# A change to a kernel

A Trainium2 kernel in Tile for eight cores. Each change is traced through the code before it is run; then its result is given, and at the end why.

## The inputs

From the reference program:

~~~python
D_MODEL = 1024
BATCH = 1
SEQ = 256
DEPTH = 2
GRID_W = 64
CTX_LEN = 256
EPS = 1e-6
N_HEADS = 8
Q_LORA = 384
KV_LORA = 256
QK_NOPE = 64
QK_ROPE = 32
V_HEAD = 64
ROPE_BASE = 10000.0
Q_BLOCK = 128
ATTN_SCALE = (QK_NOPE + QK_ROPE) ** -0.5
HY_WIDTH = 512
HY_EMB = 17
HY_FILTER_HIDDEN = 64
HY_DECAY_MIN = -math.log(1e-2) / 1.5
HY_DECAY_MAX = -math.log(1e-2) / 0.3
D_FF = 2816
N_EXPERTS = 8
TOP_K = 2
N_DENSE = (DEPTH + 1) // 2
N_MOE = DEPTH // 2
KV_START = Q_LORA
HY_START = KV_START + KV_LORA + QK_ROPE
GATE_START = HY_START + 3 * HY_WIDTH
IN_COLS = GATE_START + 2 * D_MODEL
kernel_name = 'hybrid_mla_hyena_moe_dit_trunk'
~~~

The reference program's inputs, by name, type and shape, before any split over the cores:

~~~text
x: bfloat16 [1, 256, 1024]
c: bfloat16 [1, 1024]
ctx: bfloat16 [1, 256, 1024]
c_ctx: bfloat16 [1024]
w_mod: bfloat16 [2, 1024, 6144]
b_mod: bfloat16 [2, 6144]
norm1_g: bfloat16 [2, 1024]
norm2_g: bfloat16 [2, 1024]
w_in: bfloat16 [2, 1024, 4256]
q_norm_g: bfloat16 [2, 384]
kv_norm_g: bfloat16 [2, 256]
w_uq: bfloat16 [2, 384, 768]
w_uk: bfloat16 [2, 256, 512]
w_uv: bfloat16 [2, 256, 512]
hy_short_w: bfloat16 [2, 3, 1536]
hy_short_b: bfloat16 [2, 1536]
hy_w1: bfloat16 [2, 17, 64]
hy_b1: bfloat16 [2, 64]
hy_w2: bfloat16 [2, 64, 64]
hy_b2: bfloat16 [2, 64]
hy_w3: bfloat16 [2, 64, 1024]
hy_freq: bfloat16 [2, 64]
hy_decay: bfloat16 [2, 2, 512]
hy_bias: bfloat16 [2, 512]
w_br_attn: bfloat16 [2, 512, 1024]
w_br_hy: bfloat16 [2, 512, 1024]
w_out: bfloat16 [2, 1024, 1024]
ffn_w_gate: bfloat16 [1, 1024, 2816]
ffn_w_up: bfloat16 [1, 1024, 2816]
ffn_w_down: bfloat16 [1, 2816, 1024]
moe_router: bfloat16 [1, 1024, 8]
moe_w_gate: bfloat16 [1, 8, 1024, 2816]
moe_w_up: bfloat16 [1, 8, 1024, 2816]
moe_w_down: bfloat16 [1, 8, 2816, 1024]
final_g: bfloat16 [1024]
~~~

## The kernel

This version passes the check below. Parts that the changes do not touch are left out, as marked.

~~~python
import math
import numpy as np
import concourse.bass as bass
from concourse import mybir
BF = mybir.dt.bfloat16
F16 = mybir.dt.float16
F32 = mybir.dt.float32
U32 = mybir.dt.uint32
ACT = mybir.ActivationFunctionType
ALU = mybir.AluOpType
AX = mybir.AxisListType
CORES = ("core_a", "core_b", "hbm")
GROUPS = [list(range(8))]
EPS = 1e-6
D = 1024
def input_shard_spec():
    return {
        "x": (None, CORES, None),
        "ctx": (None, CORES, None),
        "w_uq": (None, None, CORES),
        "w_uk": (None, None, CORES),
        "w_uv": (None, None, CORES),
# ... lines 23 to 31 left out
def _tables():
# ... lines 33 to 56 left out
    col = np.tile(np.arange(64, dtype=f32), 4)
# ... lines 58 to 66 left out
    krow = np.zeros((8, 64, 64), f32)
# ... lines 68 to 100 left out
    t["iota"] = np.tile(np.arange(256, dtype=f32)[None, :], (128, 1))
    t["eye8"] = np.eye(8, dtype=f32)
    return t
def kernel(tc, ins, outs):
    nc = tc.nc
    T = {k: nc.inline_tensor(v, name="tab_" + k) for k, v in _tables().items()}
    spid = nc.sync.partition_id()
    V, S, G, PE = nc.vector, nc.scalar, nc.gpsimd, nc.tensor
    ds = bass.ds
    import contextlib
    stack = contextlib.ExitStack()
    with stack:
        P = stack.enter_context(tc.sbuf_pool(name="p1", bufs=1))
        P2 = stack.enter_context(tc.sbuf_pool(name="p2", bufs=2))
        PS = stack.enter_context(tc.psum_pool(name="psmm", bufs=6))
        PT = stack.enter_context(tc.psum_pool(name="pstr", bufs=2))
        def sb(name, shape, dt=F32, tag=None, pool=P):
            return pool.tile(shape, dt, name=name, tag=tag or name)
        def mm_ps(name, shape=(128, 512)):
            return PS.tile(list(shape), F32, name=name, tag="mm")
        def tr_ps(name, shape, dt=F16):
            return PT.tile(list(shape), dt, name=name, tag="tr")
        adma = nc.scalar.dma_start
        hold = [None]
        def after(ins):
            hold[0] = ins.ins
        def dma(out, in_):
            d = nc.sync.dma_start(out=out, in_=in_)
            if hold[0] is not None:
                tc.add_manual_dep(d.ins, hold[0].name,
                                  mybir.DependencyInfo(mybir.DependencyClass.Sync, mybir.DependencyReason.DATA),
                                  reason="bulk load behind the exchange")
            return d
        rows = sb("rows", [64, 128], BF)
        rowb = sb("rowb", [32, 128], BF)
        adma(out=rows[0:8, :], in_=ins["c"].rearrange("o (k p) -> (o k) p", p=128))
        adma(out=rows[8:16, :], in_=ins["c_ctx"].rearrange("(k p) -> k p", p=128))
        dma(out=rows[16:28, :],
            in_=ins["b_mod"].rearrange("l (j n) -> (l j) n", j=6)[:, ds(spid * 128, 128)])
        id16 = sb("id16", [128, 128], F16)
        adma(out=id16[:], in_=T["ident"][:, :])
        adma(out=rows[28:44, :], in_=ins["norm1_g"].rearrange("l (k p) -> (l k) p", p=128))
        x2 = sb("x2", [128, 512])
        x2b = sb("x2b", [128, 512], BF, tag="tB")
        for s, nm in ((0, "x"), (1, "ctx")):
            for h in range(2):
                adma(out=x2b[h * 64 + s * 32:h * 64 + s * 32 + 32, :],
                     in_=ins[nm][0][:, h * 512:(h + 1) * 512])
        k32 = sb("k32", [128, 392], F32)
        adma(out=k32[:], in_=T["pk32"][:, :])
        adma(out=rowb[0:16, :], in_=ins["norm2_g"].rearrange("l (k p) -> (l k) p", p=128))
        adma(out=rowb[16:22, :], in_=ins["q_norm_g"].rearrange("l (k p) -> (l k) p", p=128))
        adma(out=rowb[22:26, :], in_=ins["kv_norm_g"].rearrange("l (k p) -> (l k) p", p=128))
        ident = id16[:]
        wmods, wlats, whgs, wuqs, wuks, wuvs, wbrs, wouts = {}, {}, {}, {}, {}, {}, {}, {}
        def load_wmod(l, js):
            if l not in wmods:
                wmods[l] = sb("wmod%d" % l, [128, 6, 8, 128], BF, tag="wmod")
            wv = ins["w_mod"][l].rearrange("(k p) n -> p k n", p=128)
            for j in js:
                dma(out=wmods[l][:, j, :, :], in_=wv[:, :, ds(spid * 128 + j * 1024, 128)])
        def load_win(l):
            wv = ins["w_in"][l].rearrange("(k p) n -> p k n", p=128)
            wl = sb("wlat%d" % l, [128, 8, 672], BF, tag="wlat")
            wlats[l] = wl
            return [lambda kk=kk: dma(out=wl[:, kk:kk + 2, :], in_=wv[:, kk:kk + 2, 0:672]) for kk in range(0, 8, 2)]
        def load_whg(l):
            wv = ins["w_in"][l].rearrange("(k p) n -> p k n", p=128)
            wh = sb("whg%d" % l, [128, 8, 448], BF, tag="whg")
            for g in range(3):
                dma(out=wh[:, :, g * 64:(g + 1) * 64],
                    in_=wv[:, :, ds(spid * 64 + 672 + g * 512, 64)])
            for g in range(2):
                dma(out=wh[:, :, 192 + g * 128:192 + (g + 1) * 128],
                    in_=wv[:, :, ds(spid * 128 + 2208 + g * 1024, 128)])
            whgs[l] = wh
        def load_attn(l):
            a = sb("wuqr%d" % l, [128, 3, 96], BF, tag="wuqr")
            dma(out=a[:], in_=ins["w_uq"][l].rearrange("(k p) n -> p k n", p=128))
            b = sb("wukvr%d" % l, [128, 2, 2, 64], BF, tag="wukvr")
            dma(out=b[:, 0], in_=ins["w_uk"][l].rearrange("(k p) n -> p k n", p=128))
            dma(out=b[:, 1], in_=ins["w_uv"][l].rearrange("(k p) n -> p k n", p=128))
            wuqs[l], wuks[l] = a, b
        def load_out(l):
            wb = sb("wbr%d" % l, [128, 8, 128], BF, tag="wbr")
            dma(out=wb[0:64], in_=ins["w_br_attn"][l].rearrange("(r p) n -> p r n", p=64))
            dma(out=wb[64:128], in_=ins["w_br_hy"][l].rearrange("(r p) n -> p r n", p=64))
            wbrs[l] = wb
            wo = sb("wout%d" % l, [128, 8, 1024], BF, tag="wout")
            wv = ins["w_out"][l].rearrange("(k p) n -> p k n", p=128)
            wouts[l] = wo
            return [lambda kk=kk: dma(out=wo[:, kk:kk + 1, :], in_=wv[:, kk:kk + 1, :]) for kk in range(8)]
        load_wmod(0, (1, 0))
        wl0 = load_win(0)
        wl0[0]()
        wl0[1]()
        hp = sb("hp", [64, 8], BF)
        hw1 = sb("hw1", [17, 2, 64], BF)
        hw2 = sb("hw2", [64, 2, 64], BF)
        hw3 = sb("hw3", [64, 2, 2, 64], BF)
        hdec = sb("hdec", [128, 2, 2, 64], BF)
        hbias = sb("hbias", [128, 2, 64], BF)
        hsw = sb("hsw", [8, 3, 64], BF)
        adma(out=hw1[:], in_=ins["hy_w1"].rearrange("l k n -> k l n"))
        adma(out=hw2[:], in_=ins["hy_w2"].rearrange("l k n -> k l n"))
        for i, nm in enumerate(("hy_b1", "hy_b2", "hy_freq")):
            G.dma_start(out=hp[:, 2 * i:2 * i + 2], in_=ins[nm].rearrange("l k -> k l"),
                        allow_slow_non_contiguous=True)
        zf = sb("zf", [17, 256], F32)
        adma(out=zf[:], in_=T["zfeat"][:, :])
        for l in range(2):
            dma(out=hw3[:, l], in_=ins["hy_w3"][l].rearrange("k (f c) -> k f c", f=2)[:, :, ds(spid * 64, 64)])
            dma(out=hdec[:, l], in_=ins["hy_decay"][l][:, ds(spid * 64, 64)].partition_broadcast(128))
            dma(out=hbias[:, l], in_=ins["hy_bias"][l][ds(spid * 64, 64)].partition_broadcast(128))
        dma(out=hsw[0:6], in_=ins["hy_short_w"].rearrange("l j (g c) -> (l j) g c", g=3)[:, :, ds(spid * 64, 64)])
        dma(out=hsw[6:8], in_=ins["hy_short_b"].rearrange("l (g c) -> l g c", g=3)[:, :, ds(spid * 64, 64)])
        krow = sb("krow", [128, 64], F32)
        dma(out=krow[64:128, :], in_=T["krow"][:, :, :].rearrange("c a b -> (c a) b")[ds(spid * 64, 64), :])
        k16 = sb("k16", [128, 672], F16)
        dftm = sb("dftm", [128, 2, 512], F16)
        idftm = sb("idftm", [128, 4, 256], F16)
        ropeq = sb("ropeq", [128, 256], F32)
        bgrow = sb("bgrow", [1, 2, 2, 128], BF)
# ... lines 224 to 229 left out
        rtr = sb("rtr", [128, 8, 8], BF)
        fing = sb("fing", [128, 256], BF)
        def load_hyena_consts():
            dma(out=dftm[:], in_=T["dft"][:, :, :])
            dma(out=idftm[:], in_=T["idft"][:, :, :])
        def load_ffn():
            for kk in range(0, 8, 4):
                dma(out=fg[:, kk:kk + 4, 0:352], in_=fgv[:, kk:kk + 4, :])
                dma(out=fg[:, kk:kk + 4, 352:704], in_=fuv[:, kk:kk + 4, :])
        def load_ffn_down():
            for i in range(2):
                dma(out=fd[:, i, :], in_=ins["ffn_w_down"][0][i * 128:(i + 1) * 128, :])
            dma(out=fd[0:96, 2, :], in_=ins["ffn_w_down"][0][256:352, :])
        def load_moe_small():
            dma(out=iota[:], in_=T["iota"][:, :])
            dma(out=selc[:], in_=T["eye8"][:, :].rearrange("a b -> (a b)")[ds(spid * 8, 8)].partition_broadcast(128))
            dma(out=rtr[:], in_=ins["moe_router"][0].rearrange("(k p) e -> p k e", p=128))
            for q in range(4):
                dma(out=fing[q * 32:(q + 1) * 32, :], in_=ins["final_g"][q * 256:(q + 1) * 256].partition_broadcast(32))
        moe_q = []
        def moe_load(n):
            for _ in range(n):
                if moe_q:
                    moe_q.pop(0)()
        prm = sb("prm", [128, 44], F32)
        prb = sb("prb", [128, 26], F32)
        pst = tr_ps("prm_ps", [128, 72], BF)
        ident_b = sb("ident_b", [128, 128], BF)
        V.tensor_copy(ident_b[:], ident)
        PE.transpose(pst[:, 0:44], rows[0:44, :], ident_b[0:44, 0:44])
        V.tensor_copy(prm[:], pst[:, 0:44])
        silc = sb("silc", [128, 8, 2], F16)
        S.activation(silc[:].rearrange("p k s -> p s k"),
                     pst[:, 0:16].rearrange("p (s k) -> p s k", s=2), ACT.Silu)
        psb = tr_ps("prb_ps", [128, 72], BF)
        PE.transpose(psb[:, 0:26], rowb[0:26, :], ident_b[0:26, 0:26])
        V.tensor_copy(prb[:], psb[:, 0:26])
        def n1g(l):
            return prm[:, 28 + l * 8:36 + l * 8]
        def n2g(l):
            return prb[:, l * 8:(l + 1) * 8]
        cw_vx = sb("cw_vx", [128, 8], F32)
        cw_x0 = sb("cw_x0", [64, 8], F32)
        def conv_params():
            pst = tr_ps("cw_ps", [128, 16], BF)
            PE.transpose(pst[:, 0:8], hsw[:].rearrange("a g c -> a (g c)")[:, 0:128], ident_b[0:8, 0:8])
            PE.transpose(pst[0:64, 8:16], hsw[:].rearrange("a g c -> a (g c)")[:, 128:192], ident_b[0:8, 0:8])
            V.tensor_copy(cw_vx[:], pst[:, 0:8])
            V.tensor_copy(cw_x0[:], pst[0:64, 8:16])
        modt, grow = {}, {}
        def send(cc, sem, out, in_, pattern, sizes=None, kind="repeat"):
            return cc.remote_dma_broadcast_einops(out, in_, remote_sem=sem, sizes=sizes, **{kind: pattern})
        def mod_cols(l, parts):
            js = [j for p_ in parts for j in ((0, 1), (3, 4))[p_]]
            ps = mm_ps("ad_ps", (128, 8))
            n = len(js)
            mine = sb("admine%d%d" % (l, parts[0]), [128, n, 2], F32)
            for i, j in enumerate(js):
                for k in range(8):
                    PE.matmul(ps[:, 2 * i:2 * i + 2], lhsT=wmods[l][:, j, k, :], rhs=silc[:, k, :],
                              start=(k == 0), stop=(k == 7))
            for i, j in enumerate(js):
                last = V.tensor_scalar(mine[:, i, :], ps[:, 2 * i:2 * i + 2],
                                       prm[:, 16 + l * 6 + j:17 + l * 6 + j],
                                       1.0 if i % 2 == 1 else 0.0, ALU.add, ALU.add)
            ev = sb("adall%d%d" % (l, parts[0]), [128, 8, 2 * n], F32)
            return mine[:].rearrange("p a b -> p (a b)"), ev, last
        def mod_use(l, parts, ev):
            evv = ev[:].rearrange("p k (a i s) -> p k a i s", a=len(parts), i=2)
            for a, part in enumerate(parts):
                A = sb("moda%d%d" % (l, part), [128, 8, 2], F32)
                g = n1g(l) if part == 0 else n2g(l)
                V.tensor_tensor(A[:], evv[:, :, a, 1, :], g.unsqueeze(2).to_broadcast([128, 8, 2]), ALU.mult)
                modt[l, part] = (A, evv[:, :, a])
        def mod_rows(l):
            ps = mm_ps("gr_ps", (2, 256))
            ones2 = k16[0:1, 448:450]
            for i, j in enumerate((2, 5)):
                for k in range(8):
                    PE.matmul(ps[:, i * 128:(i + 1) * 128], lhsT=silc[:, k, :], rhs=wmods[l][:, j, k, :],
                              start=(k == 0), stop=False)
                PE.matmul(ps[:, i * 128:(i + 1) * 128], lhsT=ones2, rhs=bgrow[0:1, l, i, :],
                          start=False, stop=True)
            mine = sb("grmine%d" % l, [2, 256], F16)
            V.tensor_copy(mine[:], ps[:])
            return mine, sb("grall", [2, 8, 256], F16, tag="mr4")
# ... lines 316 to 336 left out
        def allgather(out, in_, pattern, sizes=None):
            with tc.collective(replica_groups=GROUPS, shared_outs=[out], sems=1) as cc:
                (recv,) = cc.sems
                inc = cc.remote_dma_broadcast_einops(out, in_, remote_sem=recv, repeat=pattern, sizes=sizes)
                cc.wait_inc(recv, inc, acquire=[out])
        def alltoall(out, in_, pattern, sizes=None):
            with tc.collective(replica_groups=GROUPS, shared_outs=[out], sems=1) as cc:
                (recv,) = cc.sems
                inc = cc.remote_dma_broadcast_einops(out, in_, remote_sem=recv, rearrange=pattern, sizes=sizes)
                cc.wait_inc(recv, inc, acquire=[out])
        filt = {}
        hpf = sb("hpf", [64, 6], F32)
        V.tensor_copy(hpf[:], hp[:, 0:6])
        hw1f = sb("hw1f", [17, 2, 64], F32)
        V.tensor_copy(hw1f[:], hw1[:])
        hw2f = sb("hw2f", [64, 2, 64], F32)
        V.tensor_copy(hw2f[:], hw2[:])
        def sin_of(fb, src_ps, b, fr, nm):
            MAG = 12582912.0
            a = fb[0:64, 0:256]
            V.tensor_scalar(a, src_ps, b, fr, ALU.add, ALU.mult)
            n_ = fb[0:64, 256:512]
            V.tensor_scalar(n_, a, 1.0 / (2 * math.pi), MAG, ALU.mult, ALU.add)
            V.tensor_scalar(n_, n_, MAG, 2 * math.pi, ALU.subtract, ALU.mult)
            V.tensor_tensor(a, a, n_, ALU.subtract)
            V.tensor_scalar(a, a, math.pi, -math.pi, ALU.min, ALU.max)
            o = fb[0:64, 512 + 256 * nm:768 + 256 * nm]
            S.activation(o, a, ACT.Sin)
            return o
        def hyena_filter(l):
            fb = sb("fb%d" % l, [128, 2048], F32, tag="agB")
            ps = mm_ps("f1", (64, 256))
            PE.matmul(ps[:], lhsT=hw1f[:, l, :], rhs=zf[:], start=True, stop=True)
            h1 = sin_of(fb, ps[:], hpf[:, l:l + 1], hpf[:, 4 + l:5 + l], 0)
            ps = mm_ps("f2", (64, 256))
            PE.matmul(ps[:], lhsT=hw2f[:, l, :], rhs=h1, start=True, stop=True)
            h2 = sin_of(fb, ps[:], hpf[:, 2 + l:3 + l], hpf[:, 4 + l:5 + l], 1)
            w3 = fb[0:64, 1024:1152]
            V.tensor_copy(w3, hw3[:, l].rearrange("p a b -> p (a b)"))
            dabs = fb[:, 1152:1280]
            S.activation(dabs, hdec[:, l].rearrange("p a b -> p (a b)"), ACT.Abs)
            kk = fb[:, 1280:1536].rearrange("p (a b) -> p a b", a=2)
            for i in range(2):
                S.activation(kk[:, i, :], dabs, ACT.Exp, scale=k32[:, 387 + i:388 + i])
            ps = mm_ps("f3", (128, 256))
            for i in range(2):
                PE.matmul(ps[:, i * 128:(i + 1) * 128], lhsT=h2[:, i * 128:(i + 1) * 128], rhs=w3,
                          start=True, stop=True)
            V.tensor_tensor(fb[:, 1280:1536], fb[:, 1280:1536], ps[:], ALU.mult)
            V.memset(kk[0:1, 0, 64:128], 0.0)
            ka = fb[:, 1536:1792]
            S.activation(ka, fb[:, 1280:1536], ACT.Abs)
            ps = mm_ps("f4", (128, 128))
            for i in range(2):
                PE.matmul(ps[:], lhsT=k32[:, 256:384], rhs=ka[:, i * 128:(i + 1) * 128],
                          start=(i == 0), stop=(i == 1))
            rn = fb[:, 1792:1856]
            rn1 = fb[:, 1856:1984]
            V.tensor_copy(rn1, ps[:])
            V.tensor_tensor(rn, rn1[:, 0:64], rn1[:, 64:128], ALU.add)
            V.reciprocal(rn, rn)
            V.tensor_tensor(kk.rearrange("p i (f c) -> p (i f) c", f=2),
                            kk.rearrange("p i (f c) -> p (i f) c", f=2),
                            rn.unsqueeze(1).to_broadcast([128, 4, 64]), ALU.mult)
            sd = sb("sd", [128, 2, 2, 64], F16, tag="sd")
            kv = kk.rearrange("p i (f c) -> p i f c", f=2)
            V.tensor_tensor(sd[:, 0], kv[:, :, 0, :], kv[:, :, 1, :], ALU.add)
            V.tensor_tensor(sd[:, 1], kv[:, :, 0, :], kv[:, :, 1, :], ALU.subtract)
            ps = mm_ps("f5", (128, 320))
            for ft in range(4):
                for i in range(2):
                    PE.matmul(ps[:, ft * 64:(ft + 1) * 64], lhsT=dftm[:, i, ft * 128:(ft + 1) * 128],
                              rhs=sd[:, 0 if ft < 2 else 1, i, :], start=(i == 0), stop=(i == 1))
            for i in range(2):
                PE.matmul(ps[0:1, 256:320], lhsT=dftm[:, i, 256:257], rhs=sd[:, 0, i, :],
                          start=(i == 0), stop=(i == 1))
            p1 = sb("fp1_%d" % l, [128, 2, 64], F32)
            p2 = sb("fp2_%d" % l, [128, 2, 64], F32)
            p4 = sb("fp4_%d" % l, [128, 2, 64], F32)
            V.tensor_tensor(p1[:], ps[:, 0:128].rearrange("p (a c) -> p a c", a=2),
                            hbias[:, l].unsqueeze(1).to_broadcast([128, 2, 64]), ALU.add)
            V.tensor_copy(p2[:], ps[:, 128:256].rearrange("p (a c) -> p a c", a=2))
            V.memset(p2[0:1, 0, :], 0.0)
            V.tensor_copy(p4[:], p1[:])
            V.tensor_tensor(p4[0:1, 0, :], ps[0:1, 256:320], hbias[0:1, l], ALU.add)
            filt[l] = (p1, p2, p4)
        I32 = mybir.dt.int32
        def rsqrt4(src, eps, nm):
            w = sb("rq" + nm, [128, 8], F32, tag="rq", pool=P2)
            x, x4, y, t, z, t2, z2 = (w[:, i:i + 1] for i in range(7))
            V.tensor_scalar(x, src, eps, None, ALU.add)
            V.tensor_scalar(x4, src, eps, 0.25, ALU.add, ALU.mult)
            V.tensor_scalar(y.bitcast(I32), x.bitcast(I32), -0.5, float(0x5F3759DF), ALU.mult, ALU.add)
            V.scalar_tensor_tensor(t, y, x, y, ALU.mult, ALU.mult)
            V.scalar_tensor_tensor(z, t, -3.0, y, ALU.add, ALU.mult)
            V.scalar_tensor_tensor(t2, z, x4, z, ALU.mult, ALU.mult)
            V.scalar_tensor_tensor(z2, t2, -3.0, z, ALU.add, ALU.mult)
            return z2
        def row_rstd(xt, width, pair, nm):
            junk = sb("junk", [128, 512], BF, tag="tA")
            ss = sb("ss" + nm, [128, 1], F32)
            S.activation(junk[:, 0:width], xt, ACT.Square, accum_out=ss[:])
            ps = mm_ps("ss_ps", (128, 1))
            PE.matmul(ps[:], lhsT=pair, rhs=ss[:], start=True, stop=True)
            return rsqrt4(ps[:], D * EPS, nm)
        def norm_T(l, part, streams, nm):
            r = row_rstd(x2[:], 512, k32[:, 0:128], nm)
            xn = sb("xn", [128, 512], F16, tag="xn")
# ... lines 445 to 459 left out
        attw = {}
        def attn_weights(l):
            wq = sb("wqx%d" % l, [128, 3, 128], F16, tag="wqx")
            for j in range(3):
                g = prb[:, 16 + l * 3 + j:17 + l * 3 + j]
                V.tensor_scalar(wq[:, j, 0:96], wuqs[l][:, j, :], g, None, ALU.mult)
            V.tensor_copy(wq[:, :, 96:112], wq[:, :, 80:96])
            V.tensor_copy(wq[:, :, 112:128], wq[:, :, 64:80])
            wkv = sb("wkv%d" % l, [128, 2, 2, 64], F16, tag="wkv")
            for j in range(2):
                g = prb[:, 22 + l * 2 + j:23 + l * 2 + j]
                V.tensor_scalar(wkv[:, :, j, :], wuks[l][:, :, j, :], g, None, ALU.mult)
            attw[l] = (wq, wkv)
        def mixer(l, w):
            nq = 2 if l == 0 else 1
            TW = 64 if l == 0 else 32
            NT = 8 * TW
            W = nq * 256
            hT = sb("hT%d" % l, [128, 8, 8, TW], F16, tag="agA")
            LT = sb("LT%d" % l, [128, 8, 384], F16, tag="agL")
# ... lines 480 to 524 left out
            def proj(c0, m):
                ps = mm_ps("proj")
                for k in range(8):
                    PE.matmul(ps[0:m, 0:W], lhsT=wh[:, k, c0:c0 + m], rhs=hTv[:, k],
                              start=(k == 0), stop=(k == 7))
                return ps
# ... lines 531 to 543 left out
            OC = sb("OC%d" % l, [128, 8, W], F16, tag="agB")
# ... lines 545 to 553 left out
            for ft in range(4):
                for hf in range(2):
                    PE.matmul(fp[:, ft, 0:nq, :], lhsT=dftm[:, hf, ft * 128:(ft + 1) * 128],
                              rhs=zz[:, hf, 0:nq, :], start=(hf == 0), stop=(hf == 1))
            p1, p2, p4 = filt[l]
            YY = sb("YY", [128, 4, 2, 64], F16, tag="YY")
            ta = sb("ya", [128, 2, 2, 64], F32, tag="ya")
            tb = sb("yb", [128, 2, 2, 64], F32, tag="yb")
            tc_ = sb("yc", [128, 2, 2, 64], F32, tag="tA")
            def bc(p_):
                return p_[:].unsqueeze(2).to_broadcast([128, 2, nq, 64])
            fr, fi = fp[:, 0:2, 0:nq], fp[:, 2:4, 0:nq]
            V.tensor_tensor(ta[:, :, 0:nq], fr, bc(p1), ALU.mult)
            V.tensor_tensor(tb[:, :, 0:nq], fi, bc(p2), ALU.mult)
            V.tensor_tensor(tc_[:, :, 0:nq], fr, bc(p2), ALU.mult)
            G.tensor_tensor(YY[:, 0:2, 0:nq], ta[:, :, 0:nq], tb[:, :, 0:nq], ALU.subtract)
            td = sb("yd", [128, 2, 2, 64], F32, tag="sg")
            V.tensor_tensor(td[:, :, 0:nq], fi, bc(p4), ALU.mult)
            V.tensor_tensor(YY[:, 2:4, 0:nq], tc_[:, :, 0:nq], td[:, :, 0:nq], ALU.add)
            yp = mm_ps("yp", (64, 2, 256))
# ... lines 574 to 688 left out
        wgu = {}
        wdt = {}
        nxt = [0, 0]
        def queue_group(t_):
            g = nxt[0]
            nxt[0] += 1
            wgu[g] = t_
            for a, wv in ((0, wgv), (1, wuv_)):
                for kk in (0, 4):
                    moe_q.append(lambda a=a, wv=wv, kk=kk: dma(
                        out=t_[:, a, kk:kk + 4], in_=wv[:, kk:kk + 4, g * 256:(g + 1) * 256]))
        def queue_down(t_, n):
            for i in range(n):
                f = nxt[1]
                if f >= 22:
                    return
                nxt[1] += 1
                wdt[f] = t_[:, i * 1024:(i + 1) * 1024]
                moe_q.append(lambda f=f: dma(out=wdt[f], in_=wdv[:, f, :]))
        def gview(ap):
            return ap.rearrange("p (a k n) -> p a k n", a=2, k=8)
        mine, ev, last = mod_cols(0, (0,))
        V.tensor_copy(x2[:], x2b[:])
        allgather(ev[:], mine, "R p f -> S p R f")
        mod_use(0, (0,), ev)
        after(last)
        wl0[2]()
        wl0[3]()
        load_whg(0)
        conv_params()
        def l0_hT(i_):
            after(i_)
            load_attn(0)
            load_hyena_consts()
            dma(out=k16[:], in_=T["pk16"][:, :])
            dma(out=ropeq[:], in_=T["ropeq"][:, :])
        def l0_LT(i_):
            after(i_)
            load_wmod(0, (2, 3, 4, 5))
            for l in range(2):
                dma(out=bgrow[:, l], in_=ins["b_mod"][l:l + 1].rearrange("o (j n) -> o j n", j=6)[:, 2:6:3, ds(spid * 128, 128)])
            wo0.extend(load_out(0))
            hyena_filter(0)
            attn_weights(0)
        wo0 = []
        def l0_hy(i_):
            after(i_)
            for f in wo0[0:4]:
                f()
        def l0_att(i_):
            after(i_)
            for f in wo0[4:8]:
                f()
        def l0_mR(i_):
            after(i_)
            load_ffn()
            load_ffn_down()
        def l0_mod():
            a = mod_cols(0, (1,))
            b = mod_rows(0)
            return a, b
        def l0_moduse(m):
            mod_use(0, (1,), m[0][1])
            rows_use(0, m[1][1])
# ... lines 753 to 761 left out
        load_wmod(1, (1, 0, 2, 3, 4, 5))
        for f in load_win(1):
            f()
        load_whg(1)
        load_attn(1)
        wo1 = load_out(1)
        load_moe_small()
        for g in range(4):
            queue_group(gview(sb("wgu%d" % g, [128, 4096], BF)[:]))
        moe_load(6)
        act = sb("fact", [128, 3, 4, 8, 16], BF, tag="th")
        for ft in range(3):
            m = 128 if ft < 2 else 96
            pg = mm_ps("pg")
            pu = mm_ps("pu")
            for kh in range(2):
                for o_, ps in ((0, pg), (352, pu)):
                    for k in range(kh * 4, kh * 4 + 4):
                        PE.matmul(ps[0:m], lhsT=fg[:, k, o_ + ft * 128:o_ + ft * 128 + m], rhs=h2T[:, :, k, :],
                                  start=(k == 0), stop=(k == 7))
            sg = sb("sg", [128, 512], F32, tag="sg")
            S.activation(sg[0:m], pg[0:m], ACT.Silu)
            V.tensor_tensor(act[0:m, ft].rearrange("p i r t -> p r i t"),
                            sg[0:m].rearrange("p (r i t) -> p r i t", r=8, i=4),
                            pu[0:m].rearrange("p (r i t) -> p r i t", r=8, i=4), ALU.mult)
        y0 = sb("y0", [128, 4, 2, 512], BF, tag="y0")
        YR = sb("YR", [128, 4, 2, 512], BF, tag="agC")
        fo = mm_ps("fo")
        cc_ = tc.collective(replica_groups=GROUPS, shared_outs=[YR[:]], sems=2)
# ... lines 791 to 807 left out
        for f in wo1:
            f()
        moe_load(2)
        mine, ev, last = mod_cols(1, (0, 1))
        grm, gre = mod_rows(1)
        with tc.collective(replica_groups=GROUPS, shared_outs=[ev[:], gre[:]], sems=1) as cc:
            inc = send(cc, cc.sems[0], ev[:], mine, "R p f -> S p R f")
            inc += send(cc, cc.sems[0], gre[:], grm[:], "R p f -> S p R f")
            cc.wait_inc(cc.sems[0], inc, acquire=[ev[:], gre[:]])
        hyena_filter(1)
        attn_weights(1)
        for h in range(2):
            for i in range(4):
                PE.matmul(fo[h * 64:(h + 1) * 64, :], lhsT=k16[:, i * 64:64 + i * 64], rhs=YR[:, i, h, :],
                          start=(i == 0), stop=(i == 3), tile_position=(0, h * 64))
        tmp = sb("rtmp", [128, 512], F32, tag="tA")
        V.tensor_tensor(tmp[:], fo[:], grow[0][1][:], ALU.mult)
        V.tensor_tensor(x2[:], x2[:], tmp[:], ALU.add)
        mod_use(1, (0, 1), ev)
        rows_use(1, gre)
# ... lines 828 to 833 left out
        queue_down(sb("wd_ffnd", [128, 3072], BF, tag="ffnd")[:], 3)
        def l1_hT(i_):
            after(i_)
            moe_load(4)
        def l1_LT(i_):
            after(i_)
            moe_load(8)
            t_ = sb("wd_wlat", [128, 5120], BF, tag="wlat")
            queue_group(gview(t_[:, 0:4096]))
            queue_down(t_[:, 4096:5120], 1)
        def l1_hy(i_):
            after(i_)
            moe_load(8)
            for q in range(4):
                h = q // 2
                V.tensor_copy(x1[q * 32:(q + 1) * 32, :], x2[h * 64:h * 64 + 32, (q % 2) * 256:(q % 2 + 1) * 256])
        def l1_att(i_):
            after(i_)
            queue_down(sb("wd_whg", [128, 3072], BF, tag="whg")[:], 3)
            queue_group(gview(sb("wgu7", [128, 4096], BF, tag="agA")[:]))
            queue_group(gview(sb("wgu9", [128, 4096], BF, tag="y0")[:]))
            moe_load(6)
        def l1_mR(i_):
            after(i_)
            moe_load(6)
# ... lines 859 to 864 left out
        XA = sb("XA", [128, 2, 1024], F16, tag="mr4")
        CM = sb("CM", [128, 2, 8], F32)
# ... lines 867 to 933 left out
        yo = [sb("yo0", [128, 2, 512], BF, tag="idftm"), sb("yo1", [128, 2, 512], BF, tag="x2")]
        def moe_hidden(s0, n, nm):
            oh = sb("oh", [128, 2, 96], F16, tag="oh")
            ohw = sb("ohw", [128, 2, 96], F16, tag="ohw")
# ... lines 938 to 966 left out
            return ohT, ma
        def moe_down(ohT, ma, n, h, add):
            ys = sb("ys", [128, 1024], F16, tag="dftm")
            hsl = slice(h * 512, (h + 1) * 512)
            ps = mm_ps("md")
            for f in range(22):
                PE.matmul(ps[0:n], lhsT=ma[:, f, 0:n], rhs=wdt[f][:, hsl], start=(f == 0), stop=(f == 21))
            S.activation(ys[0:n, hsl], ps[0:n], ACT.Copy)
            for i in range(2):
                ps = mm_ps("mo")
                PE.matmul(ps[:], lhsT=ohT[0:n, i, :], rhs=ys[0:n, hsl], start=True, stop=True)
                V.tensor_tensor(yo[h][:, i, :], yo[h][:, i, :], ps[:], ALU.add)
# ... lines 979 to 991 left out
        MR = sb("MR", [128, 2, 1024], BF, tag="mr4")
# ... lines 993 to 1008 left out
        OA = sb("OA", [128, 2, 1024], BF, tag="mr4")
# ... lines 1010 to 1020 left out
~~~

## The check

Each version is built for the chip and then run in the instruction-level simulator with its race detector on. The run must end, and the outputs must be finite and agree with the reference within bounds. A version can fail by a data race, a semaphore race, a deadlock, NaN or inf, wrong values, a read of memory that it has not written, or a refusal by the build. The simulator fills memory that was never written with NaN and refuses most reads of bytes that still belong to an earlier tile. Tile gives a tile its slot at its first write; tiles of one tag take their slots in the order in which the code first writes them, while other ready work may be reordered; a deadlock over slots is found when the kernel is built.

## Change 1, to the kernel above

~~~diff
--- before.py
+++ after.py
@@ -124,34 +124,51 @@
         hold = [None]
         def after(ins):
             hold[0] = ins.ins
-        def dma(out, in_):
+        flight = []
+        def dma(out, in_, depth=4):
             d = nc.sync.dma_start(out=out, in_=in_)
+            sync = mybir.DependencyInfo(mybir.DependencyClass.Sync, mybir.DependencyReason.DATA)
             if hold[0] is not None:
-                tc.add_manual_dep(d.ins, hold[0].name,
-                                  mybir.DependencyInfo(mybir.DependencyClass.Sync, mybir.DependencyReason.DATA),
-                                  reason="bulk load behind the exchange")
+                tc.add_manual_dep(d.ins, hold[0].name, sync, reason="bulk load behind the exchange")
+            if len(flight) >= depth:
+                tc.add_manual_dep(d.ins, flight[-depth].name, sync, reason="few loads in flight")
+            flight.append(d.ins)
             return d
+        warm = sb("warm", [1, 8], F32)
+        V.memset(warm[:], 0.0)
+        S.activation(warm[:, 0:1], warm[:, 1:2], ACT.Silu)
+        def table(func, ins):
+            with tc.issue_after(ins.ins):
+                S.activation(warm[:, 2:3], warm[:, 1:2], func)
+        gdma = nc.gpsimd.dma_start
         rows = sb("rows", [64, 128], BF)
         rowb = sb("rowb", [32, 128], BF)
         adma(out=rows[0:8, :], in_=ins["c"].rearrange("o (k p) -> (o k) p", p=128))
         adma(out=rows[8:16, :], in_=ins["c_ctx"].rearrange("(k p) -> k p", p=128))
-        dma(out=rows[16:28, :],
-            in_=ins["b_mod"].rearrange("l (j n) -> (l j) n", j=6)[:, ds(spid * 128, 128)])
+        nc.sync.dma_start(out=rows[16:28, :],
+                          in_=ins["b_mod"].rearrange("l (j n) -> (l j) n", j=6)[:, ds(spid * 128, 128)])
         id16 = sb("id16", [128, 128], F16)
         adma(out=id16[:], in_=T["ident"][:, :])
-        adma(out=rows[28:44, :], in_=ins["norm1_g"].rearrange("l (k p) -> (l k) p", p=128))
+        gdma(out=rows[28:44, :], in_=ins["norm1_g"].rearrange("l (k p) -> (l k) p", p=128))
+        for i, nm in enumerate(("hy_b1", "hy_b2", "hy_freq")):
+            gdma(out=rows[44 + i:45 + i, :], in_=ins[nm].rearrange("(o l) k -> o (l k)", o=1))
+        hw1 = sb("hw1", [17, 2, 64], BF)
+        adma(out=hw1[:], in_=ins["hy_w1"].rearrange("l k n -> k l n"))
+        zf = sb("zf", [17, 256], F32)
+        adma(out=zf[:], in_=T["zfeat"][:, :])
+        hw2 = sb("hw2", [128, 64], BF)
+        adma(out=hw2[:], in_=ins["hy_w2"].rearrange("l k n -> (l k) n"))
         x2 = sb("x2", [128, 512])
         x2b = sb("x2b", [128, 512], BF, tag="tB")
         for s, nm in ((0, "x"), (1, "ctx")):
             for h in range(2):
-                adma(out=x2b[h * 64 + s * 32:h * 64 + s * 32 + 32, :],
+                gdma(out=x2b[h * 64 + s * 32:h * 64 + s * 32 + 32, :],
                      in_=ins[nm][0][:, h * 512:(h + 1) * 512])
+        gdma(out=rowb[0:16, :], in_=ins["norm2_g"].rearrange("l (k p) -> (l k) p", p=128))
+        gdma(out=rowb[16:22, :], in_=ins["q_norm_g"].rearrange("l (k p) -> (l k) p", p=128))
+        gdma(out=rowb[22:26, :], in_=ins["kv_norm_g"].rearrange("l (k p) -> (l k) p", p=128))
+        ident = id16[:]
         k32 = sb("k32", [128, 392], F32)
-        adma(out=k32[:], in_=T["pk32"][:, :])
-        adma(out=rowb[0:16, :], in_=ins["norm2_g"].rearrange("l (k p) -> (l k) p", p=128))
-        adma(out=rowb[16:22, :], in_=ins["q_norm_g"].rearrange("l (k p) -> (l k) p", p=128))
-        adma(out=rowb[22:26, :], in_=ins["kv_norm_g"].rearrange("l (k p) -> (l k) p", p=128))
-        ident = id16[:]
         wmods, wlats, whgs, wuqs, wuks, wuvs, wbrs, wouts = {}, {}, {}, {}, {}, {}, {}, {}
         def load_wmod(l, js):
             if l not in wmods:
@@ -167,13 +184,11 @@
         def load_whg(l):
             wv = ins["w_in"][l].rearrange("(k p) n -> p k n", p=128)
             wh = sb("whg%d" % l, [128, 8, 448], BF, tag="whg")
-            for g in range(3):
-                dma(out=wh[:, :, g * 64:(g + 1) * 64],
-                    in_=wv[:, :, ds(spid * 64 + 672 + g * 512, 64)])
-            for g in range(2):
-                dma(out=wh[:, :, 192 + g * 128:192 + (g + 1) * 128],
-                    in_=wv[:, :, ds(spid * 128 + 2208 + g * 1024, 128)])
             whgs[l] = wh
+            return ([lambda g=g: dma(out=wh[:, :, g * 64:(g + 1) * 64],
+                                     in_=wv[:, :, ds(spid * 64 + 672 + g * 512, 64)]) for g in range(3)]
+                    + [lambda g=g: dma(out=wh[:, :, 192 + g * 128:192 + (g + 1) * 128],
+                                       in_=wv[:, :, ds(spid * 128 + 2208 + g * 1024, 128)]) for g in (1, 0)])
         def load_attn(l):
             a = sb("wuqr%d" % l, [128, 3, 96], BF, tag="wuqr")
             dma(out=a[:], in_=ins["w_uq"][l].rearrange("(k p) n -> p k n", p=128))
@@ -191,33 +206,27 @@
             wouts[l] = wo
             return [lambda kk=kk: dma(out=wo[:, kk:kk + 1, :], in_=wv[:, kk:kk + 1, :]) for kk in range(8)]
         load_wmod(0, (1, 0))
+        dma(out=k32[:], in_=T["pk32"][:, :])
+        hw3 = sb("hw3", [128, 2, 64], BF)
+        hdec = sb("hdec", [128, 2, 2, 64], BF)
+        hbias = sb("hbias", [128, 2, 64], BF)
+        hsw = sb("hsw", [8, 3, 64], BF)
+        for l in range(2):
+            dma(out=hw3[l * 64:(l + 1) * 64], in_=ins["hy_w3"][l].rearrange("k (f c) -> k f c", f=2)[:, :, ds(spid * 64, 64)])
+            dma(out=hdec[:, l], in_=ins["hy_decay"][l][:, ds(spid * 64, 64)].partition_broadcast(128))
+        dftm = sb("dftm", [128, 2, 512], F16)
         wl0 = load_win(0)
         wl0[0]()
         wl0[1]()
-        hp = sb("hp", [64, 8], BF)
-        hw1 = sb("hw1", [17, 2, 64], BF)
-        hw2 = sb("hw2", [64, 2, 64], BF)
-        hw3 = sb("hw3", [64, 2, 2, 64], BF)
-        hdec = sb("hdec", [128, 2, 2, 64], BF)
-        hbias = sb("hbias", [128, 2, 64], BF)
-        hsw = sb("hsw", [8, 3, 64], BF)
-        adma(out=hw1[:], in_=ins["hy_w1"].rearrange("l k n -> k l n"))
-        adma(out=hw2[:], in_=ins["hy_w2"].rearrange("l k n -> k l n"))
-        for i, nm in enumerate(("hy_b1", "hy_b2", "hy_freq")):
-            G.dma_start(out=hp[:, 2 * i:2 * i + 2], in_=ins[nm].rearrange("l k -> k l"),
-                        allow_slow_non_contiguous=True)
-        zf = sb("zf", [17, 256], F32)
-        adma(out=zf[:], in_=T["zfeat"][:, :])
-        for l in range(2):
-            dma(out=hw3[:, l], in_=ins["hy_w3"][l].rearrange("k (f c) -> k f c", f=2)[:, :, ds(spid * 64, 64)])
-            dma(out=hdec[:, l], in_=ins["hy_decay"][l][:, ds(spid * 64, 64)].partition_broadcast(128))
-            dma(out=hbias[:, l], in_=ins["hy_bias"][l][ds(spid * 64, 64)].partition_broadcast(128))
-        dma(out=hsw[0:6], in_=ins["hy_short_w"].rearrange("l j (g c) -> (l j) g c", g=3)[:, :, ds(spid * 64, 64)])
-        dma(out=hsw[6:8], in_=ins["hy_short_b"].rearrange("l (g c) -> l g c", g=3)[:, :, ds(spid * 64, 64)])
         krow = sb("krow", [128, 64], F32)
-        dma(out=krow[64:128, :], in_=T["krow"][:, :, :].rearrange("c a b -> (c a) b")[ds(spid * 64, 64), :])
+        def load_mixer_small():
+            dma(out=krow[64:128, :], in_=T["krow"][:, :, :].rearrange("c a b -> (c a) b")[ds(spid * 64, 64), :])
+            for l in range(2):
+                dma(out=hbias[:, l], in_=ins["hy_bias"][l][ds(spid * 64, 64)].partition_broadcast(128))
+            dma(out=hsw[0:6], in_=ins["hy_short_w"].rearrange("l j (g c) -> (l j) g c", g=3)[:, :, ds(spid * 64, 64)])
+            dma(out=hsw[6:8], in_=ins["hy_short_b"].rearrange("l (g c) -> l g c", g=3)[:, :, ds(spid * 64, 64)])
+            dma(out=dftm[:], in_=T["dft"][:, :, :])
         k16 = sb("k16", [128, 672], F16)
-        dftm = sb("dftm", [128, 2, 512], F16)
         idftm = sb("idftm", [128, 4, 256], F16)
         ropeq = sb("ropeq", [128, 256], F32)
         bgrow = sb("bgrow", [1, 2, 2, 128], BF)
@@ -230,7 +239,6 @@
         rtr = sb("rtr", [128, 8, 8], BF)
         fing = sb("fing", [128, 256], BF)
         def load_hyena_consts():
-            dma(out=dftm[:], in_=T["dft"][:, :, :])
             dma(out=idftm[:], in_=T["idft"][:, :, :])
         def load_ffn():
             for kk in range(0, 8, 4):
@@ -251,19 +259,20 @@
             for _ in range(n):
                 if moe_q:
                     moe_q.pop(0)()
-        prm = sb("prm", [128, 44], F32)
+        prm = sb("prm", [128, 47], F32)
         prb = sb("prb", [128, 26], F32)
         pst = tr_ps("prm_ps", [128, 72], BF)
         ident_b = sb("ident_b", [128, 128], BF)
         V.tensor_copy(ident_b[:], ident)
-        PE.transpose(pst[:, 0:44], rows[0:44, :], ident_b[0:44, 0:44])
-        V.tensor_copy(prm[:], pst[:, 0:44])
+        PE.transpose(pst[:, 0:47], rows[0:47, :], ident_b[0:47, 0:47])
+        V.tensor_copy(prm[:], pst[:, 0:47])
         silc = sb("silc", [128, 8, 2], F16)
         S.activation(silc[:].rearrange("p k s -> p s k"),
                      pst[:, 0:16].rearrange("p (s k) -> p s k", s=2), ACT.Silu)
-        psb = tr_ps("prb_ps", [128, 72], BF)
-        PE.transpose(psb[:, 0:26], rowb[0:26, :], ident_b[0:26, 0:26])
-        V.tensor_copy(prb[:], psb[:, 0:26])
+        def late_params():
+            psb = tr_ps("prb_ps", [128, 72], BF)
+            PE.transpose(psb[:, 0:26], rowb[0:26, :], ident_b[0:26, 0:26])
+            V.tensor_copy(prb[:], psb[:, 0:26])
         def n1g(l):
             return prm[:, 28 + l * 8:36 + l * 8]
         def n2g(l):
@@ -345,81 +354,82 @@
                 inc = cc.remote_dma_broadcast_einops(out, in_, remote_sem=recv, rearrange=pattern, sizes=sizes)
                 cc.wait_inc(recv, inc, acquire=[out])
         filt = {}
-        hpf = sb("hpf", [64, 6], F32)
-        V.tensor_copy(hpf[:], hp[:, 0:6])
-        hw1f = sb("hw1f", [17, 2, 64], F32)
-        V.tensor_copy(hw1f[:], hw1[:])
-        hw2f = sb("hw2f", [64, 2, 64], F32)
-        V.tensor_copy(hw2f[:], hw2[:])
+        hw1f = sb("hw1f", [17, 128], F32)
+        hw2f = sb("hw2f", [128, 128], F32)
+        G.memset(hw2f[:], 0.0)
         def sin_of(fb, src_ps, b, fr, nm):
             MAG = 12582912.0
-            a = fb[0:64, 0:256]
+            a = fb[:, 0:256]
             V.tensor_scalar(a, src_ps, b, fr, ALU.add, ALU.mult)
-            n_ = fb[0:64, 256:512]
+            n_ = fb[:, 256:512]
             V.tensor_scalar(n_, a, 1.0 / (2 * math.pi), MAG, ALU.mult, ALU.add)
             V.tensor_scalar(n_, n_, MAG, 2 * math.pi, ALU.subtract, ALU.mult)
             V.tensor_tensor(a, a, n_, ALU.subtract)
             V.tensor_scalar(a, a, math.pi, -math.pi, ALU.min, ALU.max)
-            o = fb[0:64, 512 + 256 * nm:768 + 256 * nm]
+            o = fb[:, 512 + 256 * nm:768 + 256 * nm]
             S.activation(o, a, ACT.Sin)
             return o
-        def hyena_filter(l):
-            fb = sb("fb%d" % l, [128, 2048], F32, tag="agB")
-            ps = mm_ps("f1", (64, 256))
-            PE.matmul(ps[:], lhsT=hw1f[:, l, :], rhs=zf[:], start=True, stop=True)
-            h1 = sin_of(fb, ps[:], hpf[:, l:l + 1], hpf[:, 4 + l:5 + l], 0)
-            ps = mm_ps("f2", (64, 256))
-            PE.matmul(ps[:], lhsT=hw2f[:, l, :], rhs=h1, start=True, stop=True)
-            h2 = sin_of(fb, ps[:], hpf[:, 2 + l:3 + l], hpf[:, 4 + l:5 + l], 1)
-            w3 = fb[0:64, 1024:1152]
-            V.tensor_copy(w3, hw3[:, l].rearrange("p a b -> p (a b)"))
-            dabs = fb[:, 1152:1280]
-            S.activation(dabs, hdec[:, l].rearrange("p a b -> p (a b)"), ACT.Abs)
-            kk = fb[:, 1280:1536].rearrange("p (a b) -> p a b", a=2)
+        def hyena_filters():
+            fb = sb("fb", [128, 2048], F32, tag="agB")
+            V.tensor_copy(hw1f[:], hw1[:].rearrange("p l n -> p (l n)"))
+            for l in range(2):
+                V.tensor_copy(hw2f[l * 64:(l + 1) * 64, l * 64:(l + 1) * 64], hw2[l * 64:(l + 1) * 64, :])
+            ps = mm_ps("f1", (128, 256))
+            PE.matmul(ps[:], lhsT=hw1f[:], rhs=zf[:], start=True, stop=True)
+            h1 = sin_of(fb, ps[:], prm[:, 44:45], prm[:, 46:47], 0)
+            ps = mm_ps("f2", (128, 256))
+            PE.matmul(ps[:], lhsT=hw2f[:], rhs=h1, start=True, stop=True)
+            h2 = sin_of(fb, ps[:], prm[:, 45:46], prm[:, 46:47], 1)
+            w3 = fb[:, 1024:1152]
+            V.tensor_copy(w3, hw3[:].rearrange("p a b -> p (a b)"))
+            dabs = fb[:, 512:768].rearrange("p (l n) -> p l n", l=2)
+            S.activation(dabs, hdec[:].rearrange("p l a b -> p l (a b)"), ACT.Abs)
+            kf = fb[:, 1152:1664]
+            kk = kf.rearrange("p (l i n) -> p l i n", l=2, i=2)
             for i in range(2):
-                S.activation(kk[:, i, :], dabs, ACT.Exp, scale=k32[:, 387 + i:388 + i])
-            ps = mm_ps("f3", (128, 256))
+                S.activation(kk[:, :, i, :], dabs, ACT.Exp, scale=k32[:, 387 + i:388 + i])
+            for l in range(2):
+                ps = mm_ps("f3", (128, 256))
+                for i in range(2):
+                    PE.matmul(ps[:, i * 128:(i + 1) * 128], lhsT=h2[l * 64:(l + 1) * 64, i * 128:(i + 1) * 128],
+                              rhs=w3[l * 64:(l + 1) * 64, :], start=True, stop=True)
+                V.tensor_tensor(kk[:, l], kk[:, l], ps[:].rearrange("p (i n) -> p i n", i=2), ALU.mult)
+            V.memset(kk[0:1, :, 0, 64:128], 0.0)
+            ka = fb[:, 0:512]
+            S.activation(ka, kf, ACT.Abs)
+            kav = ka.rearrange("p (l i n) -> p l i n", l=2, i=2)
+            ps = mm_ps("f4", (128, 2, 128))
             for i in range(2):
-                PE.matmul(ps[:, i * 128:(i + 1) * 128], lhsT=h2[:, i * 128:(i + 1) * 128], rhs=w3,
-                          start=True, stop=True)
-            V.tensor_tensor(fb[:, 1280:1536], fb[:, 1280:1536], ps[:], ALU.mult)
-            V.memset(kk[0:1, 0, 64:128], 0.0)
-            ka = fb[:, 1536:1792]
-            S.activation(ka, fb[:, 1280:1536], ACT.Abs)
-            ps = mm_ps("f4", (128, 128))
-            for i in range(2):
-                PE.matmul(ps[:], lhsT=k32[:, 256:384], rhs=ka[:, i * 128:(i + 1) * 128],
-                          start=(i == 0), stop=(i == 1))
-            rn = fb[:, 1792:1856]
-            rn1 = fb[:, 1856:1984]
-            V.tensor_copy(rn1, ps[:])
-            V.tensor_tensor(rn, rn1[:, 0:64], rn1[:, 64:128], ALU.add)
+                PE.matmul(ps[:], lhsT=k32[:, 256:384], rhs=kav[:, :, i, :], start=(i == 0), stop=(i == 1))
+            rn1 = fb[:, 1664:1920].rearrange("p (l f c) -> p l f c", l=2, f=2)
+            rn = fb[:, 1920:2048].rearrange("p (l c) -> p l c", l=2)
+            V.tensor_copy(rn1, ps[:].rearrange("p l (f c) -> p l f c", f=2))
+            V.tensor_tensor(rn, rn1[:, :, 0], rn1[:, :, 1], ALU.add)
             V.reciprocal(rn, rn)
-            V.tensor_tensor(kk.rearrange("p i (f c) -> p (i f) c", f=2),
-                            kk.rearrange("p i (f c) -> p (i f) c", f=2),
-                            rn.unsqueeze(1).to_broadcast([128, 4, 64]), ALU.mult)
-            sd = sb("sd", [128, 2, 2, 64], F16, tag="sd")
-            kv = kk.rearrange("p i (f c) -> p i f c", f=2)
-            V.tensor_tensor(sd[:, 0], kv[:, :, 0, :], kv[:, :, 1, :], ALU.add)
-            V.tensor_tensor(sd[:, 1], kv[:, :, 0, :], kv[:, :, 1, :], ALU.subtract)
-            ps = mm_ps("f5", (128, 320))
+            k4 = kf.rearrange("p (l m c) -> p l m c", l=2, m=4)
+            V.tensor_tensor(k4, k4, rn.unsqueeze(2).to_broadcast([128, 2, 4, 64]), ALU.mult)
+            sd = sb("sd", [128, 2, 2, 2, 64], F16)
+            kv = kf.rearrange("p (l i f c) -> p (l i) f c", l=2, i=2, f=2)
+            for q, op in enumerate((ALU.add, ALU.subtract)):
+                V.tensor_tensor(sd[:, q].rearrange("p l i c -> p (l i) c"), kv[:, :, 0, :], kv[:, :, 1, :], op)
+            ps = mm_ps("f5", (128, 4, 2, 64))
             for ft in range(4):
                 for i in range(2):
-                    PE.matmul(ps[:, ft * 64:(ft + 1) * 64], lhsT=dftm[:, i, ft * 128:(ft + 1) * 128],
-                              rhs=sd[:, 0 if ft < 2 else 1, i, :], start=(i == 0), stop=(i == 1))
+                    PE.matmul(ps[:, ft], lhsT=dftm[:, i, ft * 128:(ft + 1) * 128],
+                              rhs=sd[:, 0 if ft < 2 else 1, :, i, :], start=(i == 0), stop=(i == 1))
+            pn = mm_ps("f6", (1, 2, 64))
             for i in range(2):
-                PE.matmul(ps[0:1, 256:320], lhsT=dftm[:, i, 256:257], rhs=sd[:, 0, i, :],
-                          start=(i == 0), stop=(i == 1))
-            p1 = sb("fp1_%d" % l, [128, 2, 64], F32)
-            p2 = sb("fp2_%d" % l, [128, 2, 64], F32)
-            p4 = sb("fp4_%d" % l, [128, 2, 64], F32)
-            V.tensor_tensor(p1[:], ps[:, 0:128].rearrange("p (a c) -> p a c", a=2),
-                            hbias[:, l].unsqueeze(1).to_broadcast([128, 2, 64]), ALU.add)
-            V.tensor_copy(p2[:], ps[:, 128:256].rearrange("p (a c) -> p a c", a=2))
-            V.memset(p2[0:1, 0, :], 0.0)
-            V.tensor_copy(p4[:], p1[:])
-            V.tensor_tensor(p4[0:1, 0, :], ps[0:1, 256:320], hbias[0:1, l], ALU.add)
-            filt[l] = (p1, p2, p4)
+                PE.matmul(pn[:], lhsT=dftm[:, i, 256:257], rhs=sd[:, 0, :, i, :], start=(i == 0), stop=(i == 1))
+            p1 = sb("fp1", [128, 2, 2, 64], F32)
+            p2 = sb("fp2", [128, 2, 2, 64], F32)
+            p4 = sb("fp4", [128, 2, 2, 64], F32)
+            V.tensor_tensor(p1[:], ps[:, 0:2], hbias[:].unsqueeze(1).to_broadcast([128, 2, 2, 64]), ALU.add)
+            V.tensor_copy(p2[:], ps[:, 2:4])
+            V.memset(p2[0:1, 0], 0.0)
+            G.tensor_copy(p4[:], p1[:])
+            V.tensor_tensor(p4[0:1, 0], pn[:], hbias[0:1], ALU.add)
+            for l in range(2):
+                filt[l] = (p1[:, :, l, :], p2[:, :, l, :], p4[:, :, l, :])
         I32 = mybir.dt.int32
         def rsqrt4(src, eps, nm):
             w = sb("rq" + nm, [128, 8], F32, tag="rq", pool=P2)
@@ -561,7 +571,7 @@
             tb = sb("yb", [128, 2, 2, 64], F32, tag="yb")
             tc_ = sb("yc", [128, 2, 2, 64], F32, tag="tA")
             def bc(p_):
-                return p_[:].unsqueeze(2).to_broadcast([128, 2, nq, 64])
+                return p_.unsqueeze(2).to_broadcast([128, 2, nq, 64])
             fr, fi = fp[:, 0:2, 0:nq], fp[:, 2:4, 0:nq]
             V.tensor_tensor(ta[:, :, 0:nq], fr, bc(p1), ALU.mult)
             V.tensor_tensor(tb[:, :, 0:nq], fi, bc(p2), ALU.mult)
@@ -707,6 +717,8 @@
                 moe_q.append(lambda f=f: dma(out=wdt[f], in_=wdv[:, f, :]))
         def gview(ap):
             return ap.rearrange("p (a k n) -> p a k n", a=2, k=8)
+        for g in range(4):
+            queue_group(gview(sb("wgu%d" % g, [128, 4096], BF)[:]))
         mine, ev, last = mod_cols(0, (0,))
         V.tensor_copy(x2[:], x2b[:])
         allgather(ev[:], mine, "R p f -> S p R f")
@@ -714,10 +726,17 @@
         after(last)
         wl0[2]()
         wl0[3]()
-        load_whg(0)
+        load_mixer_small()
+        wh0 = load_whg(0)
+        for f in wh0[0:3]:
+            f()
+        hyena_filters()
+        late_params()
         conv_params()
         def l0_hT(i_):
             after(i_)
+            for f in wh0[3:5]:
+                f()
             load_attn(0)
             load_hyena_consts()
             dma(out=k16[:], in_=T["pk16"][:, :])
@@ -728,13 +747,15 @@
             for l in range(2):
                 dma(out=bgrow[:, l], in_=ins["b_mod"][l:l + 1].rearrange("o (j n) -> o j n", j=6)[:, 2:6:3, ds(spid * 128, 128)])
             wo0.extend(load_out(0))
-            hyena_filter(0)
-            attn_weights(0)
+            moe_load(4)
+            with tc.issue_after(i_.ins):
+                attn_weights(0)
         wo0 = []
         def l0_hy(i_):
             after(i_)
             for f in wo0[0:4]:
                 f()
+            moe_load(2)
         def l0_att(i_):
             after(i_)
             for f in wo0[4:8]:
@@ -762,13 +783,12 @@
         load_wmod(1, (1, 0, 2, 3, 4, 5))
         for f in load_win(1):
             f()
-        load_whg(1)
+        for f in load_whg(1):
+            f()
         load_attn(1)
         wo1 = load_out(1)
         load_moe_small()
-        for g in range(4):
-            queue_group(gview(sb("wgu%d" % g, [128, 4096], BF)[:]))
-        moe_load(6)
+        moe_load(4)
         act = sb("fact", [128, 3, 4, 8, 16], BF, tag="th")
         for ft in range(3):
             m = 128 if ft < 2 else 96
@@ -780,10 +800,11 @@
                         PE.matmul(ps[0:m], lhsT=fg[:, k, o_ + ft * 128:o_ + ft * 128 + m], rhs=h2T[:, :, k, :],
                                   start=(k == 0), stop=(k == 7))
             sg = sb("sg", [128, 512], F32, tag="sg")
-            S.activation(sg[0:m], pg[0:m], ACT.Silu)
-            V.tensor_tensor(act[0:m, ft].rearrange("p i r t -> p r i t"),
+            si = S.activation(sg[0:m], pg[0:m], ACT.Silu)
+            acti = V.tensor_tensor(act[0:m, ft].rearrange("p i r t -> p r i t"),
                             sg[0:m].rearrange("p (r i t) -> p r i t", r=8, i=4),
                             pu[0:m].rearrange("p (r i t) -> p r i t", r=8, i=4), ALU.mult)
+        table(ACT.Exp, si)
         y0 = sb("y0", [128, 4, 2, 512], BF, tag="y0")
         YR = sb("YR", [128, 4, 2, 512], BF, tag="agC")
         fo = mm_ps("fo")
@@ -814,8 +835,8 @@
             inc = send(cc, cc.sems[0], ev[:], mine, "R p f -> S p R f")
             inc += send(cc, cc.sems[0], gre[:], grm[:], "R p f -> S p R f")
             cc.wait_inc(cc.sems[0], inc, acquire=[ev[:], gre[:]])
-        hyena_filter(1)
-        attn_weights(1)
+        with tc.issue_after(yi.ins):
+            attn_weights(1)
         for h in range(2):
             for i in range(4):
                 PE.matmul(fo[h * 64:(h + 1) * 64, :], lhsT=k16[:, i * 64:64 + i * 64], rhs=YR[:, i, h, :],
~~~

### Trace

**1. The diff in order.**
- `dma` gains `flight` and `depth=4`: each sync load gets a Sync edge to the load four before it.
- `warm` [1,8], a Silu, `table`, and `gdma` are new.
- `rows[16:28]` goes straight to the sync queue. `rows[28:44]`, `x2b` and `rowb` go through `gdma`. Rows 44 to 46 are new.
- `hw1`, `zf`, `hw2` load earlier; `hw2` becomes [128,64].
- `k32` moves to `dma`; `hw3` becomes [128,2,64]; `hp` and `hpf` go.
- `load_whg` returns closures, gates in the order (1, 0).
- `load_mixer_small` takes `krow`, `hbias`, `hsw`, `dftm`.
- `prm` has 47 columns; `prb` moves into `late_params`.
- `hyena_filters` handles both layers in one `fb` (tag `agB`); `filt` holds APs.
- `queue_group` calls move up and `moe_load` counts change.
- `attn_weights` sits inside `issue_after`; `table(ACT.Exp, si)` is added.

**2. The load chain.** Does `flight[-depth]` create a cycle? Load 0 to load 3 find `len(flight)` at 0 to 3, so no edge. Load 4 names load 0, load 5 names load 1, and load n names load n−4. Every edge points to an earlier load. A cycle would need an earlier load to wait on later code, through a slot. `wmod1` waits for the readers of `wmod0`, which are `mod_cols(0, (1,))` and `mod_rows(0)`, reached through `l0_mod`. The mixer lines that call it are left out, but `load_wmod(1, ...)` is issued in the same place as before. The `wgu0` to `wgu3` tiles have tags of their own. The edges are Sync, so completion is waited for. No cycle appears in the printed lines.

**3. `rows` and its transpose.** Who writes the 47 rows? 0:8 and 8:16 by `adma`, 16:28 by sync, 28:44 by `gdma`, and 44, 45, 46 by the loop over `hy_b1`, `hy_b2`, `hy_freq`. A [2,64] input viewed `"(o l) k -> o (l k)"` with o=1 is [1,128], matching `rows[44 + i:45 + i, :]`. After the transpose, `prm[:, 44]` at partition l·64+k is b1 of layer l, column 45 is b2, column 46 is freq. `prm` is fp32.

**4. An odd bf16 transpose.** `pst[:, 0:47]` has an odd count. The Trainium skill's PSUM page says that a transpose of 2-byte elements writes them in pairs, and that an odd count zeroes the half-word after the last element. Here the output is one unit-step run starting at the tile's beginning. Pairs (0,1) to (44,45) land whole, element 46 is paired with zero, and the zero falls on column 47. `pst` has 72 columns and only 0:47 and 0:16 are read. Column 47 has no reader, so the values hold. Whether the builder objects to an odd count is not shown.

**5. First filter layers.** `hw1f` [17,128] from `hw1` viewed (l n), against `zf` [17,256], gives [128,256]: layer 0 in partitions 0–63 and layer 1 in 64–127. `hw2f` is zeroed by `G.memset(hw2f[:], 0.0)`, then the copies fill [0:64,0:64] and [64:128,64:128]. Tile orders the copies behind the memset. The off-diagonal blocks are therefore written and zero, so the K=128 product keeps the layers apart. `sin_of` uses columns 44/46 and then 45/46, as `hpf` did per layer.

**6. Ranges inside `fb`.** In fp32 columns: `a` 0:256, `n_` 256:512, `h1` 512:768, `h2` 768:1024, `w3` 1024:1152, `kf` 1152:1664, `rn1` 1664:1920, `rn` 1920:2048. `dabs` reuses 512:768 after the f2 matmul has read `h1`, and `ka` reuses 0:512 after `h2` is made. These are overlaps in one tile, and Tile tracks WAR and RAW there. The total is 2048 columns, exactly the tile.

**7. f3 row groups.** For l=1, `lhsT=h2[64:128, ...]` and `rhs=w3[64:128, :]` both start at partition 64, a legal row start, with K=64. Could two row tiles write one bank together? Each l calls `mm_ps("f3", ...)`, so the two write different PSUM tiles, and two live tiles never share a bank. No collision.

**8. Norm and spectrum.** `kav[:, :, i, :]` is [128,2,128], 256 columns into f4. `rn1` is [128,l,f,c]; `rn` sums f. `k4` splits 256 into m=4 by c=64, with m = 2i+f, and broadcasts `rn` over m. `sd` is [q,l,i,c]; the right operand `sd[:, q, :, i, :]` is [128,2,64]. f5 holds 4·2·64 = 512 fp32, which is 2048 bytes and one bank. Its groups run one after another: ft=1's start clears bits after ft=0 has finished, and data stays. f6 is a separate tile, row 0 only.

**9. `p1`, `p2`, `p4`.** `ps[:, 0:2]` is [128,ft,l,c] and `hbias[:].unsqueeze(1)` broadcasts over ft. `G.tensor_copy(p4[:], p1[:])` is SBUF to SBUF, legal for GpSimd. `p4[0:1, 0]` is then overwritten from `pn` plus `hbias`, one PSUM input. `p1[:, :, l, :]` is [128,2,64], and `bc` drops its own `[:]`, so the shape [128,2,nq,64] is unchanged.

**10. Are the inputs there first?** `load_mixer_small()` precedes `hyena_filters()`, so `dftm` and `hbias` have writers, and `hsw` precedes `conv_params()`. `hw3` fills both halves in its l loop. `late_params()` precedes every `prb` reader: `n2g` in part 1 and `attn_weights`. `mod_use(0, (0,), ev)` needs only `prm`.

**11. The gate weights.** The columns from 192 of `wh` are written in `l0_hT`, not before the mixer. `proj` reads them as `lhsT`, against `hTv`. The call point of the callback is left out; the same callback also loads `k16` and the attention weights. No printed line puts a gate projection ahead of it.

**12. MoE queue counts.** Four groups give 16 entries. New pops are 4+2+4+2 = 12, then 4 in `l1_hT`: 16. With the three `ffnd` entries queued too, `l1_LT` takes up to 8. Before, 6+2+4 = 12, and `l1_LT` took up to 8 as well. The new version is four entries ahead before `wd_wlat`. `wgv` must exist at the earlier call; its definition is left out.

**13. Edges and tables.** `warm[:, 1:2]` is covered by the memset before either activation. `table` names the last `si`. `issue_after` adds edges to earlier instructions only. `yi` is defined, if anywhere, in left-out lines.

**14. Slots and space.** `fb` keeps 8 KiB in `agB` and finishes before `OC0`. The `fp` tiles total 3 KiB as before; `sd` grows 512 bytes against savings in `hw2`, `hw3`, `hp`, `hpf`. Growth is small.

**15. Weighing.** No printed line leads to a fault. The riskiest new access is the block-diagonal `hw2f` read with K=128, closed by `G.memset(hw2f[:], 0.0)`; next is the odd transpose, whose stray zero has no reader. What remains is the unseen `wgv`, `yi` and callback positions. The forecast is that the version passes.

Verdict before the run: it passes the check (chance of passing: 75 in 100).

### Result

The version passed the check.

## Why change 1 passed

A near version produced NaN or inf:

~~~text
concourse.bass_interp.WorkerFailure: Worker process crashed during simulation: 1 (exit code 1), 2 (exit code 1), 3 (exit code 1), 4 (exit code 1), 5 (exit code 1), 6 (exit code 1), 7 (exit code 1), 8 (exit code 1)
Worker 1 raised bass_rust.NonfiniteError: cw_ps_280 has 1024 nan elements, 100%
(The other workers' errors are in this exception's `raised`, and on stderr.)
~~~

From that version to this one:

~~~diff
--- before.py
+++ after.py
@@ -724,7 +724,4 @@
         allgather(ev[:], mine, "R p f -> S p R f")
         mod_use(0, (0,), ev)
-        hyena_filters()
-        late_params()
-        conv_params()
         after(last)
         wl0[2]()
@@ -734,4 +731,7 @@
         for f in wh0[0:3]:
             f()
+        hyena_filters()
+        late_params()
+        conv_params()
         def l0_hT(i_):
             after(i_)
~~~

The place most easily broken is the order between the deferred small loads and the code that reads them. Change 1 moves the loads of `hsw`, `hbias`, `krow` and `dftm` into `load_mixer_small()`. `conv_params()` transposes `hsw`, and `hyena_filters()` reads `dftm` and `hbias`. In this version `load_mixer_small()` is called after `wl0[3]()`, and `hyena_filters()`, `late_params()` and `conv_params()` come after the first three `wh0` loads, so each tile has its writer first.

The near version calls the three functions straight after `mod_use(0, (0,), ev)`, ahead of `after(last)` and the loads that follow. Tile derives dependencies from accesses in the order the code makes them, so a read traced before its load does not wait for it. The message reports `cw_ps_280 has 1024 nan elements, 100%`. The first transpose in `conv_params()` writes `pst[:, 0:8]`, 128 × 8 = 1024 elements, all from `hsw`; the second writes 64 × 8 = 512, so the count fits the first transpose's result. `dftm` and `hbias` would be read early too; no message names them.

The rule, writer before reader in program order, comes from the code and Tile's tracking; the NaN fill comes from the check.

On a chip. No chip run of this version is shown, and a pass in the simulator leaves that open.

The trace in hindsight. Step 10 decided it: "`load_mixer_small()` precedes `hyena_filters()`" and "`hsw` precedes `conv_params()`" are the order the near version breaks. Step 15 ranks `hw2f` as riskiest, whereas the near run failed on `hsw`; that memset was sound but was not the tested place.

Step 14 is right at "The `fp` tiles total 3 KiB as before": each new tile is 2·2·64·4 = 1024 bytes, three make 3 KiB, and before six of 512 bytes made 3 KiB, so the total stands; its "`sd` grows 512 bytes" is also right (512 to 1024). Step 2's list of the readers of `wmod0` is incomplete: `mod_cols(0, (0,))` reads it too, but it comes earlier in the code and makes no cycle. Steps 11, 12 and 13 rested on left-out lines (callback positions, `wgv`, `yi`); the pass settles them, and the builder's view of step 4's odd transpose.

To carry over. When loads are moved into a function called later, check that every reader of each moved tile is traced after that call, including readers inside other helper functions.
